# A change to a kernel

A Trainium2 kernel in raw Bass. Each change is traced through the code before it is run; then its result is given, and at the end why.

## The inputs

From the reference program:

~~~python
D_MODEL = 1024
BATCH = 1
SEQ = 512
DEPTH = 2
GRID_W = 64
CTX_LEN = 256
HEAD_DIM = 64
NA_HEADS = 4
NA_WIN_R = 8
NA_WIN_C = 16
ML_HEADS = 4
ML_CONV = 3
ML_CHUNK = 128
MLA_HEADS = 8
MLA_NOPE = 64
MLA_ROPE = 32
MLA_V = 64
Q_LORA = 384
KV_LORA = 256
NA_W = NA_HEADS * HEAD_DIM
ML_W = ML_HEADS * HEAD_DIM
MLA_W = MLA_HEADS * MLA_V
D_MIX = NA_W + ML_W + MLA_W
D_FF = -(-8 * D_MODEL // (3 * 256)) * 256
ROPE_BASE = 10000.0
EPS = 1e-6
Q_BLOCK = 128
NA_SCALE = HEAD_DIM ** -0.5
MLA_SCALE = (MLA_NOPE + MLA_ROPE) ** -0.5
IN_SPLITS = (NA_W, NA_W, NA_W, ML_W, ML_W, ML_W, ML_W, 4 * ML_HEADS, Q_LORA, KV_LORA, MLA_ROPE)
IN_OFFSETS = tuple(sum(IN_SPLITS[:i + 1]) for i in range(len(IN_SPLITS) - 1))
D_IN = sum(IN_SPLITS)
kernel_name = 'hybrid_na_mlstm_mla_dit_block'
_drawn_inputs = setup_inputs
def setup_inputs(seed: int = 0) -> dict:
    key = jax.random.key(seed)
    ks = jax.random.split(key, 24)
    D = D_MODEL
    def nrm(k, shape, s):
        return jax.random.normal(k, shape, jnp.float32) * s
    lin = jnp.linspace(3.0, 6.0, ML_HEADS, dtype=jnp.float32)
    zer = jnp.zeros((ML_HEADS,), jnp.float32)
    gate_base = jnp.concatenate([zer, lin, zer, lin])[None, :]
    return {
        'x': nrm(ks[0], (BATCH, SEQ, D), 1.0),
        'c': nrm(ks[1], (BATCH, D), 1.0),
        'ctx': nrm(ks[2], (BATCH, CTX_LEN, D), 1.0),
        'c_ctx': nrm(ks[3], (D,), 1.0),
        'w_mod': nrm(ks[4], (DEPTH, D, 6 * D), 0.5 * D ** -0.5),
        'b_mod': nrm(ks[5], (DEPTH, 6 * D), 0.02),
        'g_mix': 1.0 + nrm(ks[6], (DEPTH, D), 0.05),
        'g_ffn': 1.0 + nrm(ks[7], (DEPTH, D), 0.05),
        'w_in': nrm(ks[8], (DEPTH, D, D_IN), D ** -0.5),
        'b_gate': gate_base + nrm(ks[9], (DEPTH, 4 * ML_HEADS), 0.1),
        'na_qk_gain': 1.0 + nrm(ks[10], (DEPTH, 2, HEAD_DIM), 0.05),
        'na_rpb': nrm(ks[11], (DEPTH, NA_HEADS, 2 * NA_WIN_R - 1, 2 * NA_WIN_C - 1), 0.2),
        'ml_conv_w': nrm(ks[12], (DEPTH, ML_CONV, 2 * ML_W), ML_CONV ** -0.5),
        'ml_conv_b': nrm(ks[13], (DEPTH, 2 * ML_W), 0.02),
        'ml_head_gain': 1.0 + nrm(ks[14], (DEPTH, ML_HEADS, HEAD_DIM), 0.05),
        'mla_gq': 1.0 + nrm(ks[15], (DEPTH, Q_LORA), 0.05),
        'mla_gkv': 1.0 + nrm(ks[16], (DEPTH, KV_LORA), 0.05),
        'w_uq': nrm(ks[17], (DEPTH, Q_LORA, MLA_HEADS * (MLA_NOPE + MLA_ROPE)), Q_LORA ** -0.5),
        'w_ukv': nrm(ks[18], (DEPTH, KV_LORA, MLA_HEADS * (MLA_NOPE + MLA_V)), KV_LORA ** -0.5),
        'mla_qk_gain': 1.0 + nrm(ks[19], (DEPTH, 2, MLA_NOPE + MLA_ROPE), 0.05),
        'w_out': nrm(ks[20], (DEPTH, D_MIX, D), D_MIX ** -0.5),
        'w_ffn_in': nrm(ks[21], (DEPTH, D, 2 * D_FF), D ** -0.5),
        'w_ffn_out': nrm(ks[22], (DEPTH, D_FF, D), D_FF ** -0.5),
    }
def setup_inputs(seed=0):
    import zlib
    import numpy as np
    out = dict(_drawn_inputs(seed))
    spreads = {}
    factors = {'g_mix': 6.633,
     'na_qk_gain': 8.0,
     'na_rpb': 8.0,
     'ml_conv_b': 36.826,
     'ml_head_gain': 8.0,
     'mla_gq': 8.0,
     'mla_gkv': 8.0,
     'mla_qk_gain': 8.0}
    for name, (base, spread) in spreads.items():
        noise = np.random.default_rng([zlib.crc32(name.encode()), seed]).standard_normal(out[name].shape)
        drawn = base * np.exp(spread * noise) if base else spread * noise
        out[name] = __import__('jax').numpy.asarray(drawn.astype(out[name].dtype))
    for name, factor in factors.items():
        out[name] = (out[name] * factor).astype(out[name].dtype)
    return out
~~~

## The kernel

This version passes the check below. Parts that the changes do not touch are left out, as marked.

~~~python
import concourse.bass as bass
from concourse import mybir
from contextlib import ExitStack
import numpy as np
D_MODEL, SEQ, CTX_LEN, DEPTH = 1024, 512, 256, 2
TOK = CTX_LEN + SEQ
GRID_W, HEAD_DIM = 64, 64
NA_HEADS, NA_WIN_R, NA_WIN_C = 4, 8, 16
ML_HEADS, ML_CHUNK = 4, 128
MLA_HEADS, NOPE, ROPE, V_DIM = 8, 64, 32, 64
QK_DIM = NOPE + ROPE
Q_LORA, KV_LORA = 384, 256
# ... lines 13 to 15 left out
P = 128
KT = D_MODEL // P
TT = TOK // P
# ... lines 19 to 22 left out
NEG = -1.0e30
UW = 1024
NA_V, NA_QK, NA_OUT = 0, 2, 6
ML_G, ML_QK, ML_O, ML_V, ML_OUT = 8, 9, 13, 15, 17
MA_CQ, MA_KR, MA_CKV, MA_V, MA_HEAD, MA_OUT = 19, 22, 23, 25, 26, 30
FF0 = 34
FF_GROUPS = (8, 8, 6)
assert sum(FF_GROUPS) * P == D_FF
FF_IN, FF_OUT = [], []
_u = FF0
for _n in FF_GROUPS:
    FF_IN.append(_u)
    FF_OUT.append(_u + 2 * _n)
    _u += 2 * _n + KT
# ... lines 37 to 42 stand in the diff
C_CONV = 70
# ... lines 44 to 47 left out
def psum_pair(ps, n):
    return ps[:, 1024 * n + 256:1024 * n + 1024]
def v_banks(ps, b):
    return ps[:, 1024 * b:1024 * b + 1024].rearrange("p (t n) -> p t n", t=2)[:, :, 0:256]
def build(nc, x_t, c_t, w_mod, w_stream, cols, rpb, c_f32, c_rope, c_gate, c_dir, out):
# ... lines 53 to 55 left out
    with es:
        def sb(name, shape, dt=fp32, stack=es):
            return stack.enter_context(nc.sbuf_tensor(name, shape, dt))
        def sem(name):
            return es.enter_context(nc.semaphore(name))
        xres = sb("xres", [P, KT, TOK])
        hhi = sb("hhi", [P, KT, TOK], fp32r)
        hlo = sb("hlo", [P, KT, TOK], fp32r)
# ... lines 64 to 82 stand in the diff
        def bank(n):
            return psum[:, 512 * n:512 * n + 512]
# ... lines 85 to 94 stand in the diff
                     vhi=a("navhi", [P, TT, 256], fp32r), vlo=a("navlo", [P, TT, 256], fp32r),
                     bias=a("nabias", [P, NA_HEADS, 16, GRID_W]),
                     ohi=a("naohi", [P, 2, TOK], fp32r), olo=a("naolo", [P, 2, TOK], fp32r),
# ... lines 98 to 117 left out
        def ma_scope(a):
# ... lines 119 to 125 left out
            with ExitStack() as s:
                d.update(sqq=sb("masqq", [P, TOK], fp32, s), t=sb("mat", [P, TOK], fp32, s),
                         t2=sb("mat2", [P, TOK], fp32, s), r=sb("mar", [P, 2, TOK], fp32, s))
            d.update(pthi=a("mapthi", [P, 2, TT, 256], fp32r), ptlo=a("maptlo", [P, 2, TT, 256], fp32r))
            return d
# ... lines 131 to 146 stand in the diff
        t_ps, pt_hi, pt_lo = sem("probsT"), sem("probsT_hi"), sem("probsT_lo")
        inv_ps, pv_ps, o_lo = sem("inv_rows"), sem("pv"), sem("o_lo")
        x_free = sem("x_free")
        ff_free = sem("ff_free")
        ff_sa, ff_uf, ff_uhi = sem("ff_silu"), sem("ff_prod"), sem("ff_uhi")
        ev_ps, ev_a, ev_d = sem("ev_ps"), sem("ev_a"), sem("ev_d")
        out_done = sem("out_done")
        sq2, rs2 = sem("head_squares"), sem("head_rsqrt")
        bias_ps, bias_ev, o_ps = sem("bias_ps"), sem("bias_ev"), sem("o_ps")
# ... lines 156 to 164 stand in the diff
            return 1 if r0 == 0 else 0
# ... lines 166 to 191 left out
        T_ = counts(["tm", "dec", "kt0", "kt1", "kt2"]
                    + ["st0", "cr0"] + [f"{x}{r + (x != 'in')}" for r in range(8) for x in ("cr", "st", "in")
                                        if (x == "in" or r < 7) and (x != "st" or r % 2)]
                    + [f"{x}{n}" for n in range(TT) for x in ("x", "u") if (n or x == "u") and (n < TT - 1 or x == "x")]
                    + ["ht"])
# ... lines 197 to 207 left out
        MD_ = counts(["cq", "ck"] + [f"{x}{h}" for h in range(MLA_HEADS) for x in ("dk", "dq")])
# ... lines 209 to 229 stand in the diff
            sp.wait_ge(out_done, 16 * KT)
        @block.gpsimd
        def _(pool):
            def lo(u, q, first=False):
# ... lines 234 to 244 left out
        def _(act):
            A = nc.scalar.activation
            chain, hi_next, nph, smalls = [0], [0], [0], [0]
            def seq(ins):
                chain[0] += 1
                ins.then_inc(act_chain, 1)
                act.wait_ge(act_chain, chain[0])
            def hi(u, q, first=False):
                if isinstance(u, int):
                    act.wait_ge(raw_full[q % RAW], 16 * (u // RAW + 1))
                if not first:
                    act.wait_ge(w_used, u - 1)
                A(whi[:, q % 2, :], raw[:, q % RAW, :], ACT.Copy).then_inc(hi_done, 1)
            def his(upto):
                while hi_next[0] < min(upto, DEPTH * UNITS):
                    hi(hi_next[0], hi_next[0], first=hi_next[0] < 2)
                    hi_next[0] += 1
            def barrier(next_unit):
                his(next_unit + 2)
                nph[0] += 1
                act.drain().then_inc(act_phase, 1)
                act.wait_ge(pe_phase, nph[0])
                act.wait_ge(dve_phase, nph[0])
# ... lines 268 to 272 left out
                nc.scalar.preload_act_table_set("natural_log_exp_and_others")
# ... lines 274 to 299 stand in the diff
                    if k >= 2:
                        act.wait_ge(sq_used, n0 + k - 1)
# ... lines 302 to 307 stand in the diff
                    for r0, r1 in rr:
                        ins = A(hhi[:, k, r0:r1], NRM["t"][:, k % 2, r0:r1], ACT.Identity,
                                bias=mods[:, l, 24 * which + k, cls(r0):cls(r0) + 1])
                    ins.then_inc(h_hi, 1)
            def na_inputs(l):
                small(NA["rb"][:, :], rpb[l])
                act.wait_ge(w_used, u0(l, NA_V) + 2)
# ... lines 315 to 320 stand in the diff
                    act.wait_ge(w_used, u + 1)
                    his(u + 3)
# ... lines 323 to 360 left out
            def ml_act(l, full):
# ... lines 362 to 401 left out
                def weights(r):
# ... lines 403 to 408 left out
                    for c in range(TT):
                        ins = A(e[:, d, P * c:P * c + P], psum_pair(psum, 1)[:, P * c:P * c + P], ACT.Exp,
                                bias=tm[:, c, 0, 32 * d + h:32 * d + h + 1])
                    ins.then_inc(ml_a, 1)
                weights(0)
                for r in range(8):
# ... lines 415 to 426 stand in the diff
                act.wait_ge(ml_d, D_(l, "ssq"))
                rsqrt_of(ML["ssq"][:, :, :], ML["ssq"][:, :, :], 1.0 / HEAD_DIM).then_inc(ml_a, 1)
# ... lines 429 to 451 left out
            def ma_head_act(l, h, full):
# ... lines 453 to 466 left out
                rsqrt_of(MA["r"][:, 1, :], psum_pair(psum, sk), 1.0 / QK_DIM).then_inc(ma_a, 1)
                act.wait_ge(ma_t, MT_(l, f"tq{h}"))
                if h % 2:
                    act.wait_ge(ma_d, MD_(l, f"dq{h - 1}"))
# ... lines 471 to 506 stand in the diff
                for pr in range(2):
                    na_pair(l, pr, full)
                    barrier(u0(l, NA_QK) + 2 * pr + 2)
                    att_act(NA, l, "na", (2 * pr, 2 * pr + 1), 1.0)
                    barrier(u0(l, NA_QK) + 2 * pr + 2)
# ... lines 512 to 529 left out
        def _(pe):
            mm = nc.tensor.matmul
            nph = [0]
            def barrier():
                nph[0] += 1
                pe.drain().then_inc(pe_phase, 1)
                pe.wait_ge(act_phase, nph[0])
                pe.wait_ge(dve_phase, nph[0])
            def mm3(dst, ah, al, bh, bl, first, last):
                mm(dst, ah, bh, start=first, stop=False)
                mm(dst, ah, bl, start=False, stop=False)
                return mm(dst, al, bh, start=False, stop=last)
            def unit(u):
                pe.wait_ge(lo_done, u + 1)
                return whi[:, u % 2, :], wlo[:, u % 2, :]
            def feature_unit(u, pair, rr, srch=None, srcl=None, m=P, nk=KT, at=0, done=True, tiles=None, last=None):
                srch, srcl = (hhi, hlo) if srch is None else (srch, srcl)
                wh, wl = whi[:, u % 2, :], wlo[:, u % 2, :]
                for r0, r1 in rr:
                    dst = psum_pair(psum, pair)[0:m, r0:r1]
                    for k in range(nk):
                        c = at + k * m
                        if tiles is not None and r0 == rr[0][0]:
                            pe.wait_ge(h_lo, tiles + k + 1)
                        if last is not None and r0 == rr[0][0] and k == nk - 1:
                            pe.wait_ge(ff_free, last)
                        ins = mm3(dst, wh[:, c:c + m], wl[:, c:c + m], srch[:, k, r0:r1], srcl[:, k, r0:r1],
                                  k == 0, k == nk - 1)
                if done:
                    ins.then_inc(w_used, 1)
                return ins
            def out_units(l, part, ubase, nk, oh, ol, rr):
                per = UW // (nk * P)
                for m in range(KT):
# ... lines 564 to 566 left out
                    g = l * XPL + part * KT + m
                    if g - 1 > 0:
# ... lines 569 to 592 stand in the diff
                ins.then_inc(st_done, 1)
            def na_inputs(l):
                ua, ub = u0(l, NA_V), u0(l, NA_V) + 1
                (ah, al), (bh, bl) = unit(ua), unit(ub)
                for k in range(KT):
                    pe.wait_ge(h_lo, 16 * l + k + 1)
                    wh, wl = (ah, al) if k < 4 else (bh, bl)
                    c = 256 * (k % 4)
                    for t in range(TT):
                        dst = bank(t)[:, 0:256]
                        mm(dst, hhi[:, k, P * t:P * t + P], wh[:, c:c + 256], start=k == 0, stop=False)
# ... lines 604 to 609 stand in the diff
                        pe.wait_ge(bias_ev, 32 * l + 2 * (g - 1))
                    for half in (0, 64):
# ... lines 612 to 670 left out
            def ml_pe(l, full):
# ... lines 672 to 736 left out
                pe.wait_ge(ml_a, A_(l, "kt2"))
                products(0)
                exponents(0)
                for r in range(8):
                    h, d = r // 2, r % 2
                    if r < 7:
# ... lines 743 to 758 stand in the diff
# ... lines 759 to 816 left out
            def ma_head_pe(l, h, full):
# ... lines 818 to 838 left out
# ... lines 839 to 871 stand in the diff
                    na_pair(l, pr, full)
                    barrier()
# ... lines 874 to 876 left out
                    barrier()
# ... lines 878 to 884 left out
                for j in range(MLA_HEADS // 2):
# ... lines 886 to 891 left out
                    barrier()
# ... lines 893 to 895 left out
                barrier()
# ... lines 897 to 903 stand in the diff
                dve.wait_ge(dve_chain, chain[0])
            def barrier():
                nph[0] += 1
                dve.drain().then_inc(dve_phase, 1)
                dve.wait_ge(pe_phase, nph[0])
                dve.wait_ge(act_phase, nph[0])
# ... lines 910 to 929 stand in the diff
                acc = NRM["t"][:, 0, q0:]
                dve.wait_ge(sq_done, n0 + k + 1)
                if k:
                    dve.wait_ge(sq_used, n0 + k)
                    V.tensor_tensor(acc, acc, NRM["sq"][:, k % 2, q0:], ALU.add).then_inc(sq_used, 1)
                else:
                    V.tensor_copy(acc, NRM["sq"][:, 0, q0:]).then_inc(sq_used, 1)
            def norm_phase(l, which, full):
                n0 = 16 * l + 8 * which
                rr = ranges(full)
                if which:
                    add_square(l, which, full, KT - 1)
# ... lines 942 to 947 stand in the diff
                    for r0, r1 in rr:
                        ins = V.scalar_tensor_tensor(hlo[:, k, r0:r1], NRM["t"][:, k % 2, r0:r1],
                                                     mods[:, l, 24 * which + k, cls(r0):cls(r0) + 1],
                                                     hhi[:, k, r0:r1], ALU.add, ALU.subtract)
                    ins.then_inc(h_lo, 1)
# ... lines 953 to 963 left out
            def out_add(l, part, ubase, nk, full):
                per = UW // (nk * P)
                for m in range(KT):
# ... lines 967 to 974 left out
                    ins.then_inc(x_free, 1)
                    if part == 2 and m:
                        add_square(l, 1, full, m - 1)
            def na_inputs(l):
                for b in range(3):
# ... lines 980 to 985 stand in the diff
                        rs = slice(64 * half, 64 * half + 64)
                        src = bank(6 + g % 2)[rs, 0:240].rearrange("p (i h r) -> p h r i", i=4, h=NA_HEADS)
                        m = colmask[rs, 4 * g:4 * g + 4].unsqueeze(1).unsqueeze(1).broadcast_to([64, NA_HEADS, NDR, 4])
                        ins = V.tensor_tensor(NA["bias"][rs, :, half:half + NDR, 4 * g:4 * g + 4], src, m, ALU.add)
# ... lines 990 to 1055 left out
            def ml_dve(l, full):
# ... lines 1057 to 1149 left out
                def inter(n):
                    dve.wait_ge(ml_t, T_(l, f"x{n}"))
                    for d in range(2):
# ... lines 1153 to 1157 left out
                        ins = V.tensor_tensor(hin[:, 4 * d:4 * d + 4, c, :], hin[:, 4 * d:4 * d + 4, c, :],
                                              ML["hs"][:, d, :, :], ALU.add)
                        if d == 0:
# ... lines 1161 to 1166 stand in the diff
                        keys(n + 1)
# ... lines 1168 to 1222 left out
            def ma_head_dve(l, h, full):
                q0 = 0 if full else CTX_LEN
                pq, pk = (0, 1) if h % 2 == 0 else (2, 3)
                for what, buf, q, ri in (("rk", MA["t"], 0, 1), ("rq", MA["t2"], q0, 0)):
# ... lines 1227 to 1236 left out
                    hi, lo = (MA["khi"][:, h % 2], MA["klo"][:, h % 2]) if ri else (MA["qhi"][:, h % 2], MA["qlo"][:, h % 2])
                    split(hi[0:96, q:], lo[0:96, q:], buf[0:96, q:]).then_inc(ma_d, 1)
                    dve.wait_ge(ma_d, MD_(l, ("dq", "dk")[ri] + str(h)))
            def ff_dve(l, full):
                q0 = 0 if full else CTX_LEN
                j0 = 0
# ... lines 1243 to 1278 stand in the diff
                barrier()
                for pr in range(2):
                    na_pair(l, pr, full)
                    barrier()
# ... lines 1283 to 1317 left out
        for half in range(2):
# ... lines 1319 to 1327 left out
        for at, n in ((0, 0), (64, 1), (32, 2), (96, 3)):
# ... lines 1329 to 1353 left out
        j0 = 0
# ... lines 1355 to 1362 left out
def columns(g_mix, g_ffn, b_mod, na_qk_gain, b_gate, ml_conv_w, ml_conv_b, ml_head_gain, mla_gq, mla_gkv, mla_qk_gain):
    c = np.zeros((P, DEPTH, NCOL), np.float32)
    tiles = lambda v: v.reshape(-1, P).T
    for l in range(DEPTH):
# ... lines 1367 to 1384 left out
        for n, col in ((0, C_MQ), (1, C_MK)):
            g = mla_qk_gain[l, n]
            h2 = ROPE // 2
# ... lines 1388 to 1394 stand in the diff
        f[64 * a:64 * a + 64, 2 * P + 64 * a:2 * P + 64 * a + 64] = 1.0
    for i in range(4):
        for j in range(NDC):
            f[32 * i + j, 3 * P + 75 + i - j] = 1.0
# ... lines 1399 to 1405 stand in the diff
    t = np.arange(SEQ)
    ang = np.concatenate([(t // GRID_W).astype(np.float32)[:, None] * inv, (t % GRID_W).astype(np.float32)[:, None] * inv], -1)
# ... lines 1408 to 1413 left out
    gate = np.zeros((36, 12 * P + TOK), np.float32)
# ... lines 1415 to 1431 left out
    f, rope, gate, direction = tables()
# ... lines 1433 to 1456 left out
~~~

## The check

Each version is built for the chip and then run in the instruction-level simulator with its race detector on. The run must end, and the outputs must be finite and agree with the reference within bounds. A version can fail by a data race, a semaphore race, a deadlock, NaN or inf, wrong values, a read of memory that it has not written, or a refusal by the build. The simulator fills memory that was never written with NaN and refuses most reads of bytes that still belong to an earlier tile.

## Change 1, to the kernel above

~~~diff
--- before.py
+++ after.py
@@ -37,6 +37,11 @@
 UNITS = _u
 RAW = 4
 MODU = 12
+MODC = 2 * MODU
+MOD_HEAD = 8
+MOD_GATE = 12
+RING = 3
+RING_AT = 21344
 C_GMIX, C_GFFN, C_BMOD = 0, 8, 16
 C_NAQ, C_NAK = 64, 66
 C_GI, C_GF, C_GM = 67, 68, 69
@@ -64,19 +69,20 @@
         raw = sb("raw", [P, RAW, UW])
         whi = sb("whi", [P, 2, UW], fp32r)
         wlo = sb("wlo", [P, 2, UW], fp32r)
-        consts = sb("consts", [P, 3 * P + 256 + 64])
-        dirm = sb("dirm", [P, 2 * P])
+        consts = sb("consts", [P, 3 * P + 256 + 64 + 2])
         ident = consts[:, 0:P]
         ones = consts[:, P:2 * P]
         ones2 = consts[:, 2 * P:3 * P]
         band = consts[:, 3 * P:3 * P + 256]
         colmask = consts[:, 3 * P + 256:3 * P + 320]
+        msel = consts[:, 3 * P + 320:3 * P + 322]
         identb = sb("identb", [P, P], bf16)
         dirmask = sb("dirmask", [P, 2, P], bf16)
         lc = sb("lc", [P, DEPTH, NCOL])
         mods = sb("mods", [P, DEPTH, 48, 2])
         amix = sb("amix", [P, DEPTH, 2, KT, 2])
-        csil = sb("csil", [P, KT, 2])
+        cin = sb("cin", [P, KT, 2])
+        csil = sb("csil", [P, KT, 32])
         eps = sb("eps", [P, 1])
         stat = sb("stat", [P, 2, 8])
         psum = es.enter_context(nc.psum_tensor("psum", [P, 8 * 512], fp32))
@@ -85,10 +91,13 @@
         def scope(fn):
             with ExitStack() as s:
                 return fn(lambda name, shape, dt=fp32: sb(name, shape, dt, s))
-        def mod_scope(a):
-            return dict(wm=a("wm", [P, 3, KT * 512]), row=a("modrow", [2, 48 * P]))
         def norm_scope(a):
-            return dict(sq=a("n_sq", [P, 2, TOK]), r=a("n_r", [P, TOK]), t=a("n_t", [P, 2, TOK]))
+            d = dict(sq=a("n_sq", [P, 2, TOK]), r=a("n_r", [P, TOK]), t=a("n_t", [P, 2, TOK]))
+            d["wm0"] = a("wm0", [P, MOD_HEAD // 2, KT, 512])
+            return d
+        def ring_scope(a):
+            a("below_ring", [P, RING_AT])
+            return dict(wm=a("wm", [P, RING, 4, 256]), row=a("modrow", [P, 512]))
         def na_scope(a):
             d = dict(qhi=a("naqhi", [P, 2, TOK], fp32r), qlo=a("naqlo", [P, 2, TOK], fp32r),
                      khi=a("nakhi", [P, TOK], fp32r), klo=a("naklo", [P, TOK], fp32r),
@@ -131,16 +140,20 @@
         def ff_scope(a):
             return dict(uhi=a("uhi", [P, 8, TOK], fp32r), ulo=a("ulo", [P, 8, TOK], fp32r),
                         sa=a("ffsa", [P, 2, TOK]), uf=a("ffuf", [P, 2, TOK]))
-        MODS, NRM, NA, ML, MA, FF = (scope(f) for f in (mod_scope, norm_scope, na_scope, ml_scope, ma_scope, ff_scope))
-        xin = sem("xin")
-        mod_in = [sem(f"mod_in{i}") for i in range(3)]
+        RNG, NRM, NA, ML, MA, FF = (scope(f) for f in (ring_scope, norm_scope, na_scope, ml_scope, ma_scope, ff_scope))
+        mrow = RNG["row"]
+        dirm = mrow[:, 0:2 * P]
+        xin = [sem(f"xin{k}") for k in range(KT)]
+        cin_in, const_in, csil_zero = sem("cond_in"), sem("const_in"), sem("csil_zero")
+        mod0_in = [sem(f"mod0_in{i}") for i in range(MOD_HEAD // 2)]
+        ring_in = [sem(f"ring_in{i}") for i in range(RING)]
         small_in = sem("small_in")
         raw_full = [sem(f"raw_full{i}") for i in range(RAW)]
         hi_done, lo_done = sem("hi_done"), sem("lo_done")
         w_used = sem("w_used")
         pe_phase, act_phase, dve_phase = sem("pe_phase"), sem("act_phase"), sem("dve_phase")
         act_chain, dve_chain = sem("act_chain"), sem("dve_chain")
-        mod_ps, mod_row, mod_tr = sem("mod_ps"), sem("mod_row"), sem("mod_tr")
+        mod_c, mod_row, mod_tr, mod_add = (sem(x) for x in ("mod_halves", "mod_rows", "mod_turned", "mod_added"))
         sq_done, sq_used, st_done = sem("sq_done"), sem("sq_used"), sem("st_done")
         r_done, t_done, h_hi, h_lo = sem("r_done"), sem("t_done"), sem("h_hi"), sem("h_lo")
         s_ps, s_nmx, s_exp, s_rs = (sem(x) for x in ("scores", "negmax", "exps", "inv_rowsum"))
@@ -156,9 +169,22 @@
         ml_t, ml_a, ml_d = sem("ml_tensor"), sem("ml_scalar"), sem("ml_vector")
         ma_t, ma_a, ma_d = sem("ma_tensor"), sem("ma_scalar"), sem("ma_vector")
         HG = D_FF // P
+        def FFU(j):
+            at = 0
+            for g, n in enumerate(FF_GROUPS):
+                if j < at + n:
+                    return FF_IN[g] - FF0 + 2 * (j - at)
+                at += n
+            return UNITS - FF0
+        def MODN(j):
+            return j + (j >= FF_GROUPS[0]) + (j >= FF_GROUPS[0] + FF_GROUPS[1])
         XPL = 8 * (3 + len(FF_GROUPS))
         def u0(l, off):
             return l * UNITS + off
+        def ff_psum(par, ab, full):
+            if full:
+                return psum[:, 1536 * par + TOK * ab:1536 * par + TOK * ab + TOK]
+            return psum[:, 1536 * par + SEQ * ab:1536 * par + SEQ * ab + SEQ]
         def ranges(full):
             return [(CTX_LEN, TOK), (0, CTX_LEN)] if full else [(CTX_LEN, TOK)]
         def cls(r0):
@@ -209,21 +235,52 @@
         block = es.enter_context(nc.Block())
         @block.sync
         def _(sp):
+            sp.dma_start(cin[:, :, :], c_t).then_inc(cin_in, 16)
             for k in range(KT):
-                sp.dma_start(xres[:, k, :], x_t[:, k, :]).then_inc(xin, 16)
-            sp.dma_start(csil[:, :, :], c_t).then_inc(xin, 16)
-            sp.dma_start(consts[:, :], c_f32).then_inc(xin, 16)
-            sp.dma_start(dirm[:, :], c_dir).then_inc(xin, 16)
-            sp.dma_start(lc[:, :, :], cols).then_inc(xin, 16)
-            def load(u, slot):
-                sp.dma_start(raw[:, slot, :], w_stream[bass.ds(u, 1), :, :].rearrange("o p w -> (o p) w"))\
-                    .then_inc(raw_full[slot], 16)
-            for s in range(RAW):
-                load(s, s)
-            with sp.Fori(1, DEPTH * UNITS // RAW) as i:
-                for s in range(RAW):
-                    sp.wait_ge(lo_done, i * RAW + (s + 1 - RAW))
-                    load(i * RAW + s, s)
+                sp.dma_start(xres[:, k, :], x_t[:, k, :]).then_inc(xin[k], 16)
+            sp.dma_start(consts[:, :], c_f32).then_inc(const_in, 16)
+            sp.dma_start(dirm, c_dir).then_inc(const_in, 16)
+            sp.dma_start(lc[:, :, :], cols).then_inc(const_in, 16)
+            for c in range(MOD_HEAD // 2):
+                for half in range(2):
+                    sp.dma_start(NRM["wm0"][:, c, 4 * half:4 * half + 4, :],
+                                 w_mod[0, c, :, 4 * half:4 * half + 4, :]).then_inc(mod0_in[c], 16)
+            nring = [0]
+            def load(u):
+                if u >= RAW:
+                    sp.wait_ge(lo_done, u - RAW + 1)
+                sp.dma_start(raw[:, u % RAW, :], w_stream[u]).then_inc(raw_full[u % RAW], 16)
+            def load_mod(l, h):
+                n = nring[0]
+                nring[0] += 1
+                if n >= RING:
+                    sp.wait_ge(mod_c, 2 * MOD_HEAD + n - RING + 1)
+                c, at, k = h // 4, 256 * (h // 2 % 2), 4 * (h % 2)
+                sp.dma_start(RNG["wm"][:, n % RING, :, :],
+                             w_mod[l, c, :, k:k + 4, at:at + 256]).then_inc(ring_in[n % RING], 16)
+            def loads(lo, hi):
+                for u in range(lo, hi):
+                    load(u)
+            loads(0, RAW)
+            for h in range(2 * MOD_HEAD, 2 * MOD_GATE):
+                load_mod(0, h)
+            loads(RAW, ML_V + 2 + 2)
+            sp.wait_ge(pe_phase, 5)
+            for h in range(2 * MOD_GATE, 2 * MODC):
+                load_mod(0, h)
+            loads(ML_V + 4, FF0 + 4)
+            sp.wait_ge(pe_phase, 16)
+            for j in range(HG):
+                for h in range(2 * MODN(j), 2 * MODN(j) + 2):
+                    load_mod(1, h)
+                if j + 1 < HG and MODN(j + 1) > MODN(j) + 1:
+                    loads(FF0 + FFU(j) + 4, FF0 + FFU(j) + 6)
+                    for h in range(2 * MODN(j) + 2, 2 * MODN(j) + 4):
+                        load_mod(1, h)
+                    loads(FF0 + FFU(j) + 6, FF0 + FFU(j + 1) + 4)
+                else:
+                    loads(FF0 + FFU(j) + 4, FF0 + FFU(j + 1) + 4)
+            loads(UNITS + 4, DEPTH * UNITS)
             sp.wait_ge(x_free, 2 + DEPTH * XPL)
             for k in range(KT):
                 sp.dma_start(out[:, k, :], xres[:, k, CTX_LEN:TOK]).then_inc(out_done, 16)
@@ -274,26 +331,19 @@
             def small(dst, src):
                 smalls[0] += 16
                 act.dma_start(dst, src).then_inc(small_in, 16)
-            def mod_phase(l):
-                def load(n):
-                    act.dma_start(MODS["wm"][:, n % 3, :].rearrange("p (k n) -> p k n", k=KT),
-                                  w_mod[l, n]).then_inc(mod_in[n % 3], 16)
-                if l == 0:
-                    act.wait_ge(xin, 16 * (KT + 4))
-                    seq(A(csil[:, :, :], csil[:, :, :], ACT.Silu))
-                for n in range(3):
-                    load(n)
-                for n in range(MODU):
-                    act.wait_ge(mod_ps, l * MODU + n + 1)
-                    A(MODS["row"][:, 512 * n:512 * n + 512], bank(n % 2)[0:2, :], ACT.Copy).then_inc(mod_row, 1)
-                    if n + 3 < MODU:
-                        load(n + 3)
-                act.wait_ge(mod_tr, l + 1)
+            def mod_row_of(l, n, src):
+                e = l * MODC + n
+                act.wait_ge(mod_c, 2 * (e + 1))
+                if e >= 2:
+                    act.wait_ge(mod_tr, e - 1)
+                A(mrow[:, 256 * (e % 2):256 * (e % 2) + 256], src, ACT.Copy).then_inc(mod_row, 1)
             def norm_phase(l, which, full):
                 exp_ln_table()
                 n0 = 16 * l + 8 * which
                 q0 = 0 if full else CTX_LEN
                 for k in range(KT):
+                    if l == 0 and which == 0:
+                        act.wait_ge(xin[k], 16)
                     if which:
                         his(u0(l, MA_OUT) + k // 2 + 3)
                         act.wait_ge(x_free, 2 + l * XPL + 2 * KT + k + 1)
@@ -302,6 +352,9 @@
                     A(NRM["sq"][:, k % 2, q0:], xres[:, k, q0:], ACT.Square).then_inc(sq_done, 1)
                 act.wait_ge(st_done, 2 * l + which + 1)
                 rsqrt_of(NRM["r"][:, q0:], psum_pair(psum, 3)[:, q0:], 1.0 / D_MODEL).then_inc(r_done, 1)
+                if l == 0 and which == 0:
+                    for n in range(MOD_HEAD):
+                        mod_row_of(0, n, bank(n % 4)[:, 0:256])
                 for k in range(KT):
                     act.wait_ge(t_done, n0 + k + 1)
                     rr = ranges(full)
@@ -315,6 +368,9 @@
                 for b in range(3):
                     A(NA["vhi"][:, 2 * b:2 * b + 2, :], v_banks(psum, b),
                       ACT.Copy).then_inc(ev_a, 1)
+                if l == 0:
+                    for n in range(MOD_HEAD, MOD_GATE):
+                        mod_row_of(0, n, bank(6)[:, 0:256])
             def na_pair(l, pr, full):
                 for j in (0, 1):
                     u = u0(l, NA_QK) + 2 * pr + j
@@ -415,12 +471,13 @@
                     h, d = r // 2, r % 2
                     if r < 7:
                         weights(r + 1)
+                    if l == 0 and r < 6:
+                        mod_row_of(0, MOD_GATE + 2 * r, bank(6)[:, 0:256])
                     act.wait_ge(ml_t, T_(l, f"in{r}"))
-                    for g in range(2):
-                        ins = A(ML["hin"][:, 4 * d + h, 3 * g:3 * g + 3, :],
-                                bank(4 + 2 * d + g)[:, 0:390].rearrange("p (c n) -> p c n", c=3)
-                                [:, :, 65 * (h % 2):65 * (h % 2) + 65], ACT.Copy)
-                    ins.then_inc(ml_a, 1)
+                    A(ML["hin"][:, 4 * d + h, :, :], bank(4 + d)[:, 0:390].rearrange("p (c n) -> p c n", c=TT),
+                      ACT.Copy).then_inc(ml_a, 1)
+                    if l == 0 and r < 6:
+                        mod_row_of(0, MOD_GATE + 2 * r + 1, bank(6)[:, 0:256])
                 act.wait_ge(ml_d, D_(l, "hsum"))
                 sq = e[:, :, :].rearrange("p a t -> p (a t)").rearrange("p (h c n) -> p h c n", h=4, c=TT)
                 A(sq, ML["hin"][:, 0:4, :, 0:64], ACT.Square).then_inc(ml_a, 1)
@@ -471,36 +528,28 @@
                 rsqrt_of(MA["r"][:, 0, q0:], psum_pair(psum, sq_)[:, q0:], 1.0 / QK_DIM).then_inc(ma_a, 1)
             def ff_act(l, full):
                 q0 = 0 if full else CTX_LEN
-                def silu(gj, par):
-                    act.wait_ge(w_used, FFB(gj) + 2)
-                    act.wait_ge(ff_free, gj + 1)
-                    A(FF["sa"][:, par, q0:], psum_pair(psum, 2 * par)[:, q0:], ACT.Silu).then_inc(ff_sa, 1)
                 j0 = 0
                 for g, n in enumerate(FF_GROUPS):
                     b = u0(l, FF_IN[g])
-                    gj = l * HG + j0
-                    FFB = lambda x, b=b, gj=gj: b + 2 * (x - gj)
                     his(b + 4)
-                    silu(gj, 0)
-                    with act.Fori(1, n // 2) as i:
-                        for jj in range(2):
-                            for ab in range(2):
-                                q = 2 * jj + ab
-                                act.wait_ge(raw_full[(b + q) % RAW], i * 16 + 16 * ((b + q) // RAW + 1))
-                                hi(i * 4 + (b + q), b + q)
-                            if jj == 0:
-                                silu(i * 2 + (gj - 1), 1)
-                            else:
-                                silu(i * 2 + gj, 0)
-                    hi_next[0] = b + 2 * n
-                    his(b + 2 * n + 2)
-                    silu(gj + n - 1, 1)
+                    for j in range(j0, j0 + n):
+                        par, u = j % 2, b + 2 * (j - j0)
+                        act.wait_ge(w_used, u + 2)
+                        act.wait_ge(ff_free, l * HG + j + 1)
+                        A(FF["sa"][:, par, q0:], ff_psum(par, 0, full), ACT.Silu).then_inc(ff_sa, 1)
+                        his(min(u + 6, b + 2 * n + 2))
+                        if l == 0:
+                            mod_row_of(1, MODN(j), bank(6)[:, 0:256])
+                    his(u0(l, FF_OUT[g]) + 4)
+                    if l == 0 and g < len(FF_GROUPS) - 1:
+                        mod_row_of(1, MODN(j0 + n) - 1, bank(6)[:, 0:256])
                     his(u0(l, FF_OUT[g]) + KT + (2 if g < len(FF_GROUPS) - 1 else 0))
                     j0 += n
+            act.wait_ge(cin_in, 16)
+            act.wait_ge(csil_zero, 1)
+            seq(A(csil[:, :, 0:2], cin[:, :, :], ACT.Silu))
             for l in range(DEPTH):
                 full = l < DEPTH - 1
-                mod_phase(l)
-                barrier(u0(l, 0))
                 norm_phase(l, 0, True)
                 na_inputs(l)
                 barrier(u0(l, NA_QK))
@@ -569,24 +618,43 @@
                         pe.wait_ge(x_free, g - 1)
                     ins = feature_unit(u, m % 4, rr, oh, ol, nk=nk, at=(m % per) * nk * P, done=False)
                     ins.then_inc(w_used if m % per == per - 1 else o_ps, 1)
-            def mod_phase(l):
-                if l == 0:
-                    pe.wait_ge(act_chain, 1)
-                for n in range(MODU):
-                    pe.wait_ge(mod_in[n % 3], 16 * ((l * MODU + n) // 3 + 1))
+            def mod_chunk(l, n, dst, src):
+                for half in range(2):
+                    w = src(half)
+                    for j in range(4):
+                        ins = mm(dst[32 * j:32 * j + 32, 0:256], csil[:, 4 * half + j, :],
+                                 w[:, j, :], start=half == 0, stop=half == 1)
+                    ins.then_inc(mod_c, 1)
+            def mod_turn(l, n, dst):
+                e = l * MODC + n
+                pe.wait_ge(mod_row, e + 1)
+                for u in range(2):
+                    c = 256 * (e % 2) + P * u
+                    ins = mm(dst[:, 4 * n + 2 * u:4 * n + 2 * u + 2], mrow[:, c:c + P], msel, start=True, stop=True)
+                ins.then_inc(mod_tr, 1)
+            def ring_chunk(l, n):
+                e = l * MODC + n
+                pe.wait_ge(mod_row, e)
+                def src(half):
+                    h = 2 * (e - MOD_HEAD) + half
+                    pe.wait_ge(ring_in[h % RING], 16 * (h // RING + 1))
+                    return RNG["wm"][:, h % RING, :, :]
+                mod_chunk(l, n, bank(6), src)
+            def mod_head():
+                pe.wait_ge(csil_zero, 1)
+                pe.wait_ge(act_chain, 1)
+                for n in range(MOD_HEAD):
+                    pe.wait_ge(mod0_in[n // 2], 32)
+                    if n >= 4:
+                        pe.wait_ge(mod_row, n - 3)
+                    mod_chunk(0, n, bank(n % 4), lambda half: NRM["wm0"][:, n // 2, 4 * half:4 * half + 4, 256 * (n % 2):256 * (n % 2) + 256])
                     if n >= 2:
-                        pe.wait_ge(mod_row, l * MODU + n - 1)
-                    for k in range(KT):
-                        ins = mm(bank(n % 2)[0:2, :], csil[:, k, :],
-                                 MODS["wm"][:, n % 3, 512 * k:512 * k + 512], start=k == 0, stop=k == KT - 1)
-                    ins.then_inc(mod_ps, 1)
-                pe.wait_ge(mod_row, (l + 1) * MODU)
-                pe.wait_ge(xin, 16 * (KT + 4))
-                for j in range(48):
-                    ins = nc.tensor.transpose(bank(2)[:, 2 * j:2 * j + 2], MODS["row"][0:2, P * j:P * j + P],
-                                              ident[0:2, 0:2])
-                ins.then_inc(mod_tr, 1)
+                        mod_turn(0, n - 2, bank(4))
+                mod_turn(0, MOD_HEAD - 2, bank(4))
+                mod_turn(0, MOD_HEAD - 1, bank(4))
             def norm_phase(l, which, full):
+                if l == 0 and which == 0:
+                    pe.wait_ge(const_in, 48)
                 pe.wait_ge(sq_used, 8 * (2 * l + which) + KT)
                 for r0, r1 in ranges(full):
                     ins = mm(psum_pair(psum, 3)[:, r0:r1], ones, NRM["t"][:, 0, r0:r1], start=True, stop=True)
@@ -604,6 +672,13 @@
                         mm(dst, hlo[:, k, P * t:P * t + P], wh[:, c:c + 256], start=False, stop=False)
                         ins = mm(dst, hhi[:, k, P * t:P * t + P], wl[:, c:c + 256], start=False, stop=k == KT - 1)
                 ins.then_inc(w_used, 2)
+                if l == 0:
+                    for n in range(MOD_HEAD, MOD_GATE):
+                        ring_chunk(0, n)
+                        if n > MOD_HEAD:
+                            mod_turn(0, n - 1, bank(7))
+                    mod_turn(0, MOD_GATE - 1, bank(7))
+                    pe.wait_ge(mod_add, 2)
                 pe.wait_ge(small_in, SMALLS["na", l])
                 for g in range(16):
                     if g >= 2:
@@ -743,16 +818,25 @@
                         exponents(r + 1)
                         if r % 2:
                             products(h + 1)
+                    n = MOD_GATE + 2 * r
+                    if l == 0 and r < 7:
+                        if r:
+                            mod_turn(0, n - 1, bank(7))
+                        if r < 6:
+                            ring_chunk(0, n)
                     pe.wait_ge(ml_d, D_(l, f"p{r}"))
                     if r >= 2:
                         pe.wait_ge(ml_a, A_(l, f"h{r - 2}"))
                     for c in range(TT):
-                        ins = mm(bank(4 + 2 * d + c // 3)[:, 130 * (c % 3):130 * (c % 3) + 130],
-                                 e[:, d, P * c:P * c + P],
-                                 va[:, c, 2 * (h // 2):2 * (h // 2) + 2, :].rearrange("p h n -> p (h n)"),
+                        ins = mm(bank(4 + d)[:, 65 * c:65 * c + 65], e[:, d, P * c:P * c + P], va[:, c, h, :],
                                  start=True, stop=True)
                     ins.then_inc(ml_t, 1)
+                    if l == 0 and r < 6:
+                        mod_turn(0, n, bank(7))
+                        ring_chunk(0, n + 1)
                 pe.wait_ge(ml_a, A_(l, "h7"))
+                if l == 0:
+                    pe.wait_ge(mod_add, 3)
                 for n in range(TT):
                     if n:
                         pe.wait_ge(ml_d, D_(l, f"s{n - 1}"))
@@ -839,33 +923,55 @@
                 for r0, r1 in ranges(full):
                     ins = mm(psum_pair(psum, sq_)[:, r0:r1], ones[0:96, :], MA["sqq"][0:96, r0:r1], start=True, stop=True)
                 ins.then_inc(ma_t, 1)
+            def ff_in_unit(u, par, ab, full, tiles=None):
+                wh, wl = unit(u)
+                dst = ff_psum(par, ab, full)
+                if full:
+                    rr = ((0, 512), (512, TOK)) if ab == 0 else ((0, 256), (256, TOK))
+                else:
+                    rr = ((CTX_LEN, TOK),)
+                q0 = rr[0][0]
+                for i, (r0, r1) in enumerate(rr):
+                    for k in range(KT):
+                        if tiles is not None and i == 0:
+                            pe.wait_ge(h_lo, tiles + k + 1)
+                        c = P * k
+                        ins = mm3(dst[:, r0 - q0:r1 - q0], wh[:, c:c + P], wl[:, c:c + P],
+                                  hhi[:, k, r0:r1], hlo[:, k, r0:r1], k == 0, k == KT - 1)
+                ins.then_inc(w_used, 1)
             def ff_pe(l, full):
-                rr = ranges(full)
                 j0 = 0
                 for g, n in enumerate(FF_GROUPS):
                     b, bo = u0(l, FF_IN[g]), u0(l, FF_OUT[g])
-                    gj, gx = l * HG + j0, l * XPL + (3 + g) * KT
+                    gx = l * XPL + (3 + g) * KT
                     pe.wait_ge(x_free, gx + 2)
-                    with pe.Fori(0, n // 2) as i:
-                        for jj in range(2):
-                            pe.wait_ge(ff_free, i * 2 + (gj + jj + 1))
-                            for ab in range(2):
-                                q = 2 * jj + ab
-                                pe.wait_ge(lo_done, i * 4 + (b + q + 1))
-                                feature_unit(b + q, q, rr, tiles=16 * l + KT if g == q == 0 else None)
-                    pe.wait_ge(ff_free, gj + n + 1)
-                    with pe.Fori(0, KT // 2) as i:
-                        for mj in range(2):
-                            pe.wait_ge(lo_done, i * 2 + (bo + mj + 1))
-                            pe.wait_ge(x_free, i * 2 + (gx + mj + 1))
-                            feature_unit(bo + mj, mj, rr, FF["uhi"], FF["ulo"], nk=n,
-                                         last=gj + n + 2 if mj == 0 else None)
+                    for j in range(j0, j0 + n):
+                        pe.wait_ge(ff_free, l * HG + j + 1)
+                        for ab in range(2):
+                            ff_in_unit(b + 2 * (j - j0) + ab, j % 2, ab, full,
+                                       tiles=16 * l + KT if j == ab == 0 else None)
+                        if l == 0:
+                            ring_chunk(1, MODN(j))
+                            if MODN(j):
+                                mod_turn(1, MODN(j) - 1, bank(7))
+                    pe.wait_ge(ff_free, l * HG + j0 + n + 1)
+                    for m in range(KT):
+                        unit(bo + m)
+                        pe.wait_ge(x_free, gx + m + 1)
+                        feature_unit(bo + m, m % 2, ranges(full), FF["uhi"], FF["ulo"], nk=n,
+                                     last=l * HG + j0 + n + 2 if m == 0 else None)
+                        if l == 0 and m == 3:
+                            if g < len(FF_GROUPS) - 1:
+                                ring_chunk(1, MODN(j0 + n) - 1)
+                                mod_turn(1, MODN(j0 + n) - 2, bank(7))
+                            else:
+                                mod_turn(1, MODC - 1, bank(7))
                     j0 += n
             for l in range(DEPTH):
                 full = l < DEPTH - 1
-                mod_phase(l)
-                barrier()
                 norm_phase(l, 0, True)
+                if l == 0:
+                    mod_head()
                 na_inputs(l)
                 barrier()
                 for pr in range(2):
@@ -897,7 +1003,7 @@
         @block.vector
         def _(dve):
             V = nc.vector
-            chain, nph = [0], [0]
+            chain, nph, taken = [0], [0], [0]
             def seq(ins):
                 chain[0] += 1
                 ins.then_inc(dve_chain, 1)
@@ -910,20 +1016,19 @@
             def split(hi, lo, src):
                 seq(V.tensor_copy(hi, src))
                 return V.tensor_tensor(lo, src, hi, ALU.subtract)
-            def mod_phase(l):
-                if l == 0:
-                    dve.wait_ge(xin, 16 * (KT + 4))
-                    V.tensor_copy(identb[:, :], ident)
-                    V.tensor_copy(dirmask[:, :, :], dirm[:, :].rearrange("p (d s) -> p d s", d=2))
-                    seq(V.tensor_scalar(lc[:, :, C_NAQ:C_NAQ + 2], lc[:, :, C_NAQ:C_NAQ + 2],
-                                        HEAD_DIM ** -0.5, None, ALU.mult))
-                dve.wait_ge(mod_tr, l + 1)
+            def mod_take(l, n0, n1, src):
+                dve.wait_ge(mod_tr, l * MODC + n1)
+                m = 2 * (n1 - n0)
+                bias = lc[:, l, C_BMOD + 2 * n0:C_BMOD + 2 * n1].unsqueeze(2).broadcast_to([P, m, 2])
+                V.tensor_tensor(mods[:, l, 2 * n0:2 * n1, :],
+                                src[:, 4 * n0:4 * n1].rearrange("p (m c) -> p m c", c=2), bias, ALU.add)\
+                    .then_inc(mod_add, 1)
+                taken[0] += 1
+                dve.wait_ge(mod_add, taken[0])
+            def mod_mix(l, w):
                 for c in range(2):
-                    seq(V.tensor_tensor(mods[:, l, :, c], bank(2)[:, c:96:2], lc[:, l, C_BMOD:C_BMOD + 48], ALU.add))
-                for w in range(2):
-                    for c in range(2):
-                        ins = V.scalar_tensor_tensor(amix[:, l, w, :, c], mods[:, l, 24 * w + 8:24 * w + 16, c], 1.0,
-                                                     lc[:, l, C_GMIX + 8 * w:C_GMIX + 8 * w + 8], ALU.add, ALU.mult)
+                    ins = V.scalar_tensor_tensor(amix[:, l, w, :, c], mods[:, l, 24 * w + 8:24 * w + 16, c], 1.0,
+                                                 lc[:, l, C_GMIX + 8 * w:C_GMIX + 8 * w + 8], ALU.add, ALU.mult)
                 seq(ins)
             def add_square(l, which, full, k):
                 n0, q0 = 16 * l + 8 * which, 0 if full else CTX_LEN
@@ -942,6 +1047,9 @@
                 else:
                     for k in range(KT):
                         add_square(l, which, full, k)
+                if l == 0 and which == 0:
+                    mod_take(0, 0, MOD_HEAD, bank(4))
+                    mod_mix(0, 0)
                 dve.wait_ge(r_done, 2 * l + which + 1)
                 def lower(k):
                     dve.wait_ge(h_hi, n0 + k + 1)
@@ -980,6 +1088,8 @@
                     dve.wait_ge(ev_a, 3 * l + b + 1)
                     V.tensor_tensor(NA["vlo"][:, 2 * b:2 * b + 2, :], v_banks(psum, b),
                                     NA["vhi"][:, 2 * b:2 * b + 2, :], ALU.subtract)
+                if l == 0:
+                    mod_take(0, MOD_HEAD, MOD_GATE, bank(7))
                 for g in range(16):
                     dve.wait_ge(bias_ps, 16 * l + g + 1)
                     for half in range(2):
@@ -1161,6 +1271,9 @@
                             seq(ins)
                     ins.then_inc(ml_d, 1)
                 dve.wait_ge(ml_a, A_(l, "h7"))
+                if l == 0:
+                    mod_take(0, MOD_GATE, MODC, bank(7))
+                    mod_mix(0, 1)
                 keys(0)
                 for n in range(TT):
                     if n < TT - 2:
@@ -1243,36 +1356,36 @@
                 for g, n in enumerate(FF_GROUPS):
                     b, bo = u0(l, FF_IN[g]), u0(l, FF_OUT[g])
                     gj, gx = l * HG + j0, l * XPL + (3 + g) * KT
-                    with dve.Fori(0, n // 2) as i:
-                        for jj in range(2):
-                            dve.wait_ge(ff_sa, i * 2 + (gj + jj + 1))
-                            V.tensor_tensor(FF["uf"][:, jj, q0:], FF["sa"][:, jj, q0:],
-                                            psum_pair(psum, 2 * jj + 1)[:, q0:], ALU.mult).then_inc(ff_uf, 1)
-                            dve.wait_ge(ff_uf, i * 2 + (gj + jj + 1))
-                            V.tensor_copy(FF["uhi"][:, bass.ds(i * 2 + jj, 1), q0:].rearrange("p o t -> p (o t)"),
-                                          FF["uf"][:, jj, q0:]).then_inc(ff_uhi, 1)
-                            dve.wait_ge(ff_uhi, i * 2 + (gj + jj + 1))
-                            V.tensor_tensor(FF["ulo"][:, bass.ds(i * 2 + jj, 1), q0:].rearrange("p o t -> p (o t)"),
-                                            FF["uf"][:, jj, q0:],
-                                            FF["uhi"][:, bass.ds(i * 2 + jj, 1), q0:].rearrange("p o t -> p (o t)"),
-                                            ALU.subtract).then_inc(ff_free, 1)
-                    with dve.Fori(0, KT // 2) as i:
-                        for mj in range(2):
-                            dve.wait_ge(w_used, i * 2 + (bo + mj + 1))
-                            for r0, r1 in ranges(full):
-                                xm = xres[:, bass.ds(i * 2 + mj, 1), r0:r1].rearrange("p o t -> p (o t)")
-                                gate = mods[:, l, bass.ds(i * 2 + (40 + mj), 1), cls(r0):cls(r0) + 1]\
-                                    .rearrange("p o t -> p (o t)")
-                                ins = V.scalar_tensor_tensor(xm, psum_pair(psum, mj)[:, r0:r1], gate, xm,
-                                                             ALU.mult, ALU.add)
-                            ins.then_inc(x_free, 1)
+                    for j in range(j0, j0 + n):
+                        uf, hi_, lo_ = FF["uf"][:, j % 2, q0:], FF["uhi"][:, j - j0, q0:], FF["ulo"][:, j - j0, q0:]
+                        dve.wait_ge(ff_sa, l * HG + j + 1)
+                        V.tensor_tensor(uf, FF["sa"][:, j % 2, q0:], ff_psum(j % 2, 1, full), ALU.mult).then_inc(ff_uf, 1)
+                        dve.wait_ge(ff_uf, l * HG + j + 1)
+                        V.tensor_copy(hi_, uf).then_inc(ff_uhi, 1)
+                        dve.wait_ge(ff_uhi, l * HG + j + 1)
+                        V.tensor_tensor(lo_, uf, hi_, ALU.subtract).then_inc(ff_free, 1)
+                    for m in range(KT):
+                        dve.wait_ge(w_used, bo + m + 1)
+                        for r0, r1 in ranges(full):
+                            ins = V.scalar_tensor_tensor(xres[:, m, r0:r1], psum_pair(psum, m % 2)[:, r0:r1],
+                                                         mods[:, l, 40 + m, cls(r0):cls(r0) + 1],
+                                                         xres[:, m, r0:r1], ALU.mult, ALU.add)
+                        ins.then_inc(x_free, 1)
                     j0 += n
+                if l == 0:
+                    mod_take(1, 0, MODC, bank(7))
+                    mod_mix(1, 0)
+                    mod_mix(1, 1)
+            V.memset(csil[:, :, :], 0.0).then_inc(csil_zero, 1)
             V.memset(eps[:, :], EPS).then_inc(ff_free, 2)
             V.memset(stat[:, :, :], 0.0).then_inc(x_free, 2)
+            dve.wait_ge(const_in, 48)
+            V.tensor_copy(identb[:, :], ident)
+            V.tensor_copy(dirmask[:, :, :], dirm.rearrange("p (d s) -> p d s", d=2))
+            seq(V.tensor_scalar(lc[:, :, C_NAQ:C_NAQ + 2], lc[:, :, C_NAQ:C_NAQ + 2],
+                                HEAD_DIM ** -0.5, None, ALU.mult))
             for l in range(DEPTH):
                 full = l < DEPTH - 1
-                mod_phase(l)
-                barrier()
                 norm_phase(l, 0, True)
                 seq(V.drain())
                 na_inputs(l)
@@ -1388,7 +1501,7 @@
             c[:, l, col] = np.concatenate([g, g[NOPE + h2:], g[NOPE:NOPE + h2]])
     return c
 def tables():
-    f = np.zeros((P, 3 * P + 256 + 64), np.float32)
+    f = np.zeros((P, 3 * P + 256 + 64 + 2), np.float32)
     f[:, 0:P] = np.eye(P)
     f[:, P:2 * P] = 1.0
     for a in range(2):
@@ -1399,7 +1512,10 @@
     col = np.arange(GRID_W)
     start = np.clip(col - NA_WIN_C // 2, 0, GRID_W - NA_WIN_C)
     inside = (col[None, :] >= start[:, None]) & (col[None, :] < start[:, None] + NA_WIN_C)
-    f[:, 3 * P + 256:] = np.tile(np.where(inside, 0.0, NEG), (2, 1))
+    f[:, 3 * P + 256:3 * P + 320] = np.tile(np.where(inside, 0.0, NEG), (2, 1))
+    for j in range(4):
+        for c in range(2):
+            f[32 * j + c, 3 * P + 320 + c] = 1.0
     rope = np.zeros((P, 2 * SEQ + 130), np.float32)
     nf = ROPE // 4
     inv = (np.float32(ROPE_BASE) ** (-np.arange(nf, dtype=np.float32) / np.float32(nf))).astype(np.float32)
~~~

### Trace

1. The diff by hunk.
- Constants: MODC=24, MOD_HEAD=8, MOD_GATE=12, RING=3, RING_AT=21344.
- Buffers: `dirm` leaves the persistent area, `msel` and `cin` come in, `csil` becomes [P, 8, 32].
- Scopes: `mod_scope` goes, `wm0` joins NRM, and a ring scope holds `wm` and `row`. `dirm` is now `mrow[:, 0:256]`.
- Semaphores: xin[8], cin_in, const_in, csil_zero, mod0_in[4], ring_in[3], mod_c, mod_row, mod_tr, mod_add.
- Helpers: FFU, MODN, `ff_psum`.
- SP: the weight loads are unrolled and interleaved with ring loads, with waits on pe_phase 5 and 16.
- ACT: `mod_phase` and its barrier go. `mod_row_of` is placed in norm, na_inputs, ML and FF. The FF loop is unrolled.
- PE: `mod_chunk`, `mod_turn`, `ring_chunk`, `mod_head`. ML products go to bank 4+d with 65 columns. FF uses `ff_psum`.
- DVE: `mod_take` and `mod_mix`; setup moves ahead of the layer loop.
- Tables: two `msel` columns.

2. Modulation arithmetic. `mod_chunk` writes partitions 32j to 32j+31 from `csil[:, 4*half+j, :]`, with start on half 0 and stop on half 1. Each quadrant has its own group, and the zero region is bank × quadrant, as the Trainium skill's PSUM page states, so no group clears another. Row 32j+c holds tiles j and 4+j. `msel` has ones at 32j+c, so the turn sums all four quadrants. Output column 4n+2u+c matches `mods[2n+u, c]`. `csil` is zeroed, and `csil_zero` is awaited before Silu and by PE. The values are right.

3. Head handshake. PE at n=4 waits mod_row 1 before reusing bank 0, and turns chunk 2 after mod_row 3. ACT for e=2 waits mod_tr 1, given by turn 0 at n=2. The chain runs to mod_tr=8, and DVE takes bank 4. Can ACT overwrite `dirm` before DVE copies it? ACT's first row waits mod_c 2. PE reaches that chunk only after sq_used 8, which DVE raises after its `dirmask` copy. Ordered.

4. Ring. Load n≥3 waits mod_c 16+n-2, that is, half n-3 consumed. Chunk e waits ring_in[h%3] for 16*(h//3+1), with h=2(e-8)+half. For e=8, h is 0 and 1; for e=24 it is 32 and 33, matching the SP count after 8+24 loads. One load per slot is in flight. `wm0` ends at 15360+65536=80896 bytes, below the ring at 85376. Where NA, ML and MA end is left out.

5. Space, near the limit. Persistent: 106496 through `wlo`, consts 2824, identb 256, dirmask 512, mods 768, amix 256, cin 64, csil 1024, eps 4, stat 64, total 112268, plus `lc` at 8*NCOL bytes. The ring ends at 85376+12288+2048=99712. The sum is 211980+8*NCOL, against about 212,800, which leaves room up to about NCOL=100 before padding. Lines 44 to 47 are left out; columns end somewhat above 90 by the visible uses. It likely fits.

6. The removed ACT barrier. The layer loop had `mod_phase(l)` and then `barrier(u0(l, 0))`. Its body begins `his(next_unit + 2)`, which for l=0 was `his(2)`: the high parts of units 0 and 1. Who issues them now?
- Before the loop ACT does `act.wait_ge(cin_in, 16)`, `act.wait_ge(csil_zero, 1)` and the Silu; no `his`.
- `norm_phase(0, 0, True)`: `his(...)` stands under `if which:`, so it is skipped. Then come squares, `rsqrt_of`, eight `mod_row_of` and the `hhi` writes; none calls `his`.
- `na_inputs(0)`: `small(...)`, and next `act.wait_ge(w_used, u0(l, NA_V) + 2)`, that is w_used ≥ 2.
- The next `his` is in `barrier(u0(l, NA_QK))`, after that wait.

7. The other side of that wait. PE `na_inputs(0)` calls `unit(ua), unit(ub)`, which wait lo_done ≥ 1 and ≥ 2. Only afterwards does PE do `ins.then_inc(w_used, 2)`. Nothing earlier raises w_used: `mod_head` raises mod_c and mod_tr, and norm raises st_done. The Pool body (lines 234 to 244) is left out, but the low part needs the high part `whi`, and `hi` raises hi_done. So lo_done stays 0 without `hi(0)`.

Can a left-out line contain the call? Lines 268 to 272 precede the table preload and must hold `rsqrt_of` and the head of `exp_ln_table`. A `his` there is improbable, since the old code had its first two units covered by the barrier. The ACT lines from the preload through `for b in range(3)` are otherwise printed in full. For l=1 the end-of-layer barrier can supply the first two units; l=0 has no such predecessor.

8. State at the stop: ACT holds at w_used ≥ 2 with w_used 0, PE at lo_done ≥ 1, and Pool has no high part. DVE finishes the norm and waits on ev_a or w_used. SP issues units 0 to 3, the first three ring loads, then `load_mod` n=3 waits mod_c 17 while mod_c stays 16, because ring chunks follow the V products on PE. Nothing can break this cycle.

9. Remaining places. `ff_psum` with par 0 uses 0 to 1535 and par 1 uses 1536 to 3071, banks 0-2 and 3-5; ranges 0-511, 512-767, 768-1023 and 1024-1535 stay within banks. Bank 1 is shared by ab 0 and 1, but silu waits for both units and DVE waits ff_sa. Output pair 1 touches bank 3, and only after the ff_free `last` wait at m=0. Banks 6 and 7 are clear of FF.

FF mod rows: MODN skips 8 and 17, which the m==3 arm supplies. SP loads b+18 and b+19, then ring chunk 8, in the order PE needs. No second deadlock there.

ML: hin reads bank 4+d, guarded by `h{r-2}`. In ML a ring chunk first writes bank 6 at r=0; the earlier readers of that bank are left out. The 65-column operand's dtype is left out too.

10. Weighing. The missing first conversion of units 0 and 1 is met in the first layer on every schedule and needs no timing. The ring overlaps and the ML bank reuse depend on unseen lines and come later. The forecast is a hang: ACT waits for w_used 2, PE waits for lo_done 1, and nothing issues `hi(0)`. The residual doubt is a hidden call in the five lines before the preload.

Verdict before the run: it deadlocks (chance of passing: 7 in 100).

### Result

The version deadlocked.

~~~text
DeadlockException: Deadlock detected!
simulate(): machine quiescent with 14 timeline(s) still parked — deadlock:
  Core 0: PL waits for ACT, ACT waits for PE, PE waits for PL.
  The program has branches, so an instruction said to be still to come may never run.
  Core 0: PL is stuck at I-648 (TensorTensor, kernel.py:294): hi_done (Sem123) is 0 and must be >= 1. ACT I-785 (Activation, kernel.py:314) would add 1, but comes 11 instructions after I-769, where ACT is stuck; 203 more instructions would add to it.
  Core 0: ACT is stuck at I-769 (Activation, kernel.py:369
~~~

## Trying a fix

Steps 6 and 7 found it. The message agrees: PL's `hi_done` is 0 and must be 1; ACT, stopped at I-769, would raise it only 11 instructions later, at I-785. `his` must supply units 0 and 1 before ACT's `w_used` wait, without delaying the norm.

~~~diff
--- before.py
+++ after.py
@@ -365,4 +365,5 @@
             def na_inputs(l):
                 small(NA["rb"][:, :], rpb[l])
+                his(u0(l, NA_V) + 2)
                 act.wait_ge(w_used, u0(l, NA_V) + 2)
                 for b in range(3):
~~~

The first two conversions need only raw slots 0 and 1, which SP fills without waiting for `lo_done`. Pool and PE can then reach `w_used` 2. `hi_next` prevents a repeated conversion, so the barrier continues with units 2 and 3. The main risk is a fault hidden until now, in the ring's overlap with scopes whose ends are not printed, or in the new ML bank layout. The printed handshakes recount correctly. Chance of passing: 77 in 100.

The patched version failed with a data race.

~~~text
RaceCondition: Single-core race (core 0)
READ(mlrows) without proper synchronization with prior op WRITE(wm) that updates ring_in1 to 64, but this READ only waited on ring_in1 >= 48. The prior op is SDMA packets on HWDGE queue of SP (qSPDynamicHW) engines 0,1,2,3,4,5,6,7,8,9,10,11,12,13,14,15 (#49 on engine 0).
Prior Instruction I-125 :  SP DMACopy wait:S[mod_halves]>=24 out=[dt.float32@wm_set+1024:[[3072, 128], [256, 4], [1, 256]]] in=[dt.float32@w_mod_set+3145984:[[4096, 128], [512, 4], [1, 256]]] queue=qSPDynamicHW mode=Copy oob_is_err=True cce_op=AluOpType.bypass single_packet=False ant_dge_precooked=True  update:S[ring_in1]+=16
[cut]
~~~

### A second try, on top of the first

The first deadlock is gone, and a fault it hid now shows. `ring_in1` reaches 64 at its fourth load, n=10, whose own wait is 16+10-3+1=24. That is h=26, fetched in ML for chunk 13. The `mlrows` reader waited only for 48, n=7, yet reads bytes that this load overwrites. So the ring shares bytes with ML rows still in use; the change's `RING_AT` and its loads after `pe_phase` 5 cause this. A longer wait would only order the damage, and step 5 leaves little room to move the ring up. Chunks 12 to 23 must use the ring while those bytes are idle. `na_inputs` already runs chunks 8 to 11 there before any ML row exists, so it can take them all.

~~~diff
--- before.py
+++ after.py
@@ -40,5 +40,5 @@
 MODC = 2 * MODU
 MOD_HEAD = 8
-MOD_GATE = 12
+MOD_GATE = MODC
 RING = 3
 RING_AT = 21344
@@ -266,7 +266,4 @@
                 load_mod(0, h)
             loads(RAW, ML_V + 2 + 2)
-            sp.wait_ge(pe_phase, 5)
-            for h in range(2 * MOD_GATE, 2 * MODC):
-                load_mod(0, h)
             loads(ML_V + 4, FF0 + 4)
             sp.wait_ge(pe_phase, 16)
@@ -473,11 +470,7 @@
                     if r < 7:
                         weights(r + 1)
-                    if l == 0 and r < 6:
-                        mod_row_of(0, MOD_GATE + 2 * r, bank(6)[:, 0:256])
                     act.wait_ge(ml_t, T_(l, f"in{r}"))
                     A(ML["hin"][:, 4 * d + h, :, :], bank(4 + d)[:, 0:390].rearrange("p (c n) -> p c n", c=TT),
                       ACT.Copy).then_inc(ml_a, 1)
-                    if l == 0 and r < 6:
-                        mod_row_of(0, MOD_GATE + 2 * r + 1, bank(6)[:, 0:256])
                 act.wait_ge(ml_d, D_(l, "hsum"))
                 sq = e[:, :, :].rearrange("p a t -> p (a t)").rearrange("p (h c n) -> p h c n", h=4, c=TT)
@@ -820,10 +813,4 @@
                         if r % 2:
                             products(h + 1)
-                    n = MOD_GATE + 2 * r
-                    if l == 0 and r < 7:
-                        if r:
-                            mod_turn(0, n - 1, bank(7))
-                        if r < 6:
-                            ring_chunk(0, n)
                     pe.wait_ge(ml_d, D_(l, f"p{r}"))
                     if r >= 2:
@@ -833,10 +820,5 @@
                                  start=True, stop=True)
                     ins.then_inc(ml_t, 1)
-                    if l == 0 and r < 6:
-                        mod_turn(0, n, bank(7))
-                        ring_chunk(0, n + 1)
                 pe.wait_ge(ml_a, A_(l, "h7"))
-                if l == 0:
-                    pe.wait_ge(mod_add, 3)
                 for n in range(TT):
                     if n:
@@ -1274,5 +1256,4 @@
                 dve.wait_ge(ml_a, A_(l, "h7"))
                 if l == 0:
-                    mod_take(0, MOD_GATE, MODC, bank(7))
                     mod_mix(0, 1)
                 keys(0)
~~~

SP then loads halves 16 to 47 in one run, n=0 to 31, and PE, ACT and DVE handle chunks 8 to 23 before the bias groups. `mod_add` 2 still releases banks 6 and 7; the wait for 3 goes with its take. Layer 1 keeps its ring counts, since it starts at n=32 either way. ML no longer meets ring traffic. The remaining risks are overlaps in unseen NA scope lines and the FF phase, which the check may not have reached. Chance of passing: 76 in 100.

The patched version passed the check.

The pass confirms both patches together; the version was not run on a chip. The second cures the race by taking ring traffic out of layer 0's ML, at the cost of that overlap: PE's bias groups now follow 16 ring chunks instead of 4. "A longer wait would only order the damage" is wrong: a load ordered after the last read of `mlrows` spoils none of it. The message shows that the load n=10 and a read of `mlrows` meet on the same bytes, and the pass bears out that ring traffic during ML was the race. Where that read stands, and whether the rows were still needed, rests on left-out ML lines.

## Why change 1 failed

Two rules decide the case. First, an engine must issue a conversion before its own first wait that depends on it. `barrier(u0(l, 0))` had protected these lines, since its body begins with `his(next_unit + 2)`, which for layer 0 issued units 0 and 1.

Second, scopes are laid over the same SBUF bytes, so a DMA into one scope must be ordered after the last access, read or write, of each earlier use of those bytes by another scope, and it and the reads of its own data must come before the first write of each later use. For layer 0's chunks the passing version does the latter for ML. The Trainium skill's DMA page says that DMA engines do not wait on semaphores; the issuing sequencer waits before dispatch. So only SP's waits could hold the ring loads back. `pe_phase` 5 orders them after NA's attention, and the count of `mod_c` after the reads of the same ring slot; for the load n=10 of the message, neither orders it after ML's reads of its rows. Before the change `mod_phase` loaded its weights at the start of each layer, with a barrier after it, and no such DMA ran during ML.

By the code, a chip would hang on the first fault too (not run): each wait needs an increment that only a blocked engine can issue.

The trace in hindsight. The forecast was right, and for the real cause of the first failure. Steps 6 and 7 decided it by following `his(2)` out of the removed barrier and placing the next `his` after the w_used wait. Recounted: 112268 bytes persistent, ring end 99712, sum 211980, room for NCOL up to about 100, and the ring load n=3 waiting mod_c 17 against 16.

Step 7 rested on the left-out lines 268 to 272 and on the hidden Pool body. The first result settles both: no conversion was hidden there, and Pool does wait on hi_done. Step 5's guess that space suffices is settled by the program having been built.

Step 4 compared the ring with `wm0` and left open where ML ends; step 10 put the ring overlaps later and on unseen lines. The first try's run bore that doubt out: the ring lies over ML's rows. Step 9's ML doubt about the operand dtype is removed by the patched version's pass, for the simulator. Its doubt about bank 6 is not, since the patched version no longer writes ring chunks there during ML.

To carry over. When a phase and its barrier are removed, list what the barrier helper did besides synchronising, here `his(next_unit + 2)`. Then check that each such increment is still issued before the same engine's first wait that depends on it, for the first layer as well as later ones. When the removed phase's loads move into other phases, check also, for every buffer laid over the same bytes, that each load is ordered after that buffer's last access, read or write, in each earlier use, and that the load and the reads of what it brings are ordered before that buffer's first write in each later use.
